# A change to a kernel

A Trainium2 kernel in raw Bass. Each change is traced through the code before it is run; then its result is given, and at the end why.

## The inputs

From the reference program:

~~~python
D_MODEL = 1024
BATCH = 1
SEQ = 256
DEPTH = 1
D_RNN = 1344
RNN_BLOCKS = 16
RNN_BLOCK_W = D_RNN // RNN_BLOCKS
RNN_CONV_W = 4
LRU_C = 8.0
N_HEADS = 16
N_KV = 4
HEAD_DIM = 64
GROUP = N_HEADS // N_KV
CMP_LEN = 32
CMP_STRIDE = 16
CMP_HIDDEN = 128
SEL_LEN = 64
N_SELECT = 16
WINDOW = 512
Q_BLOCK = 64
D_FF = 3 * D_MODEL
FFN_CONV_W = 3
EPS = 1e-6
NEG = -1e30
FORCE = 1e6
DEPTH_2 = 2
N_MIXERS = 4
N_HEADS_2 = D_MODEL // HEAD_DIM
ROPE_THETA = 10000.0
RMS_EPS = 1e-6
NEG_INF = -1e30
ATTN_QBLOCK = 128
MOBA_BLOCK = 256
MOBA_TOPK = 3
MOBA_QCHUNK = 32
MLA_HEADS = N_HEADS_2
MLA_Q_LORA = 3 * D_MODEL // 8
MLA_KV_LORA = D_MODEL // 4
MLA_NOPE = HEAD_DIM
MLA_ROPE = HEAD_DIM // 2
MLA_V = HEAD_DIM
DIL_GROUPS = ((128, 1), (512, 4), (2048, 16))
DIL_HEADS = N_HEADS_2
DIL_BLOCK = 128
SB_HEADS = N_HEADS_2
SB_QBLOCK = 128
D_FF_2 = ((8 * D_MODEL // 3 + 255) // 256) * 256
CONV_WIDTH = 3
_drawn_inputs = setup_inputs
def setup_inputs(seed=0):
    out = dict(first_inputs(seed))
    for name, value in second_inputs(seed + 1).items():
        if name != "x":
            out[name + "_2"] = value
    return out
def setup_inputs(seed=0):
    import zlib
    import numpy as np
    out = dict(_drawn_inputs(seed))
    spreads = {}
    factors = {'norm1_g': 5.21,
     'rg_b_a': 8.0,
     'rg_b_x': 8.0,
     'q_norm_g': 8.0,
     'k_cmp_norm_g': 8.0,
     'k_slc_norm_g': 8.0,
     'k_win_norm_g': 8.0,
     'cmp_pe_k': 8.0,
     'norm2_g': 3.007,
     'ffn_conv_b': 2.933,
     'norm_mix_2': 6.633,
     'norm_ffn_2': 3.029,
     'norm_final_2': 2.842,
     'b_q_norm_2': 8.0,
     'b_kv_norm_2': 8.0,
     'ffn_conv_b_2': 4.299}
    for name, (base, spread) in spreads.items():
        noise = np.random.default_rng([zlib.crc32(name.encode()), seed]).standard_normal(out[name].shape)
        drawn = base * np.exp(spread * noise) if base else spread * noise
        out[name] = jnp.asarray(drawn.astype(out[name].dtype))
    for name, factor in factors.items():
        out[name] = (out[name] * factor).astype(out[name].dtype)
    return out
~~~

## The kernel

This version passes the check below. Parts that the changes do not touch are left out, as marked.

~~~python
import collections
from contextlib import ExitStack
import numpy as np
import concourse.bass as bass
from concourse import mybir
F32 = mybir.dt.float32
F32R = mybir.dt.float32r
ALU = mybir.AluOpType
ACT = mybir.ActivationFunctionType
AX = mybir.AxisListType
P = 128
S = 256
TT = S // P
D = 1024
DT = D // P
D_RNN, RNN_BLOCKS = 1344, 16
BW = D_RNN // RNN_BLOCKS
RT = -(-D_RNN // P)
LRU_C = 8.0
NH, NKV, HD = 16, 4, 64
KVW = NKV * HD
CL, CS = 32, 16
NC = (S - CL) // CS + 1
FF0, FF2 = 3072, 2816
QL, KVL, ROPE = 384, 256, 32
# ... lines 26 to 29 left out
RING = 6
WIN = 124
# ... lines 32 to 41 left out
        rows = np.arange(BW) + (0, BW, P + half)[which]
# ... lines 43 to 56 left out
STAGES = [("kvc", 4), ("rgate", RT), ("w1", 4), ("rx", RT), ("g", 1), ("lru", -(-len(GATES) // 8)), ("k", 4), ("q", 8),
# ... lines 58 to 61 left out
BASE, N_CHUNKS = {}, 0
for _name, _n in STAGES:
    BASE[_name] = N_CHUNKS
    N_CHUNKS += _n
SIZE = dict(STAGES)
C2_ORDER = (3, 4, 5, 0, 1, 2)
QUERIES_AHEAD = 3
# ... lines 69 to 76 left out
UNITS = latent_units()
# ... lines 78 to 109 left out
def build(nc, weight_stream, small_in, x_in, out):
    with ExitStack() as ctx:
        def sb(name, shape, dt=F32):
            return ctx.enter_context(nc.sbuf_tensor(name, shape, dt))
        def sem(name):
            return ctx.enter_context(nc.semaphore(name))
# ... lines 116 to 128 left out
        bank = [ctx.enter_context(nc.psum_tensor(f"bank{i}", [P, 512], F32)) for i in range(8)]
# ... lines 130 to 133 left out
        def tiles(at, n, w=S):
            return arena[:, at:at + n * w].rearrange("p (k t) -> p k t", t=w)
        ident = par("ident")
# ... lines 137 to 156 left out
        q0 = tiles(14080, DT)
# ... lines 158 to 160 left out
        cmp_k = arena[:, 22272:22392].rearrange("p (v n) -> p v n", v=2)
# ... lines 162 to 165 left out
        cmp_p = arena[:, 8192:9216].rearrange("p (t h c) -> p t h c", t=TT, h=NH)
        probs0 = tiles(9216, 6, 384)
        cmp_s = arena[:, 11648:12128].rearrange("p (t h c) -> p t h c", t=TT, h=NH)
        cmp_pt = tiles(12288, 8, P)
        q1 = tiles(0, 8)
        k1 = arena[:, 2048:6144].rearrange("p (v k t) -> p v k t", v=2, k=8)
# ... lines 172 to 178 left out
        k2 = tiles(4096, NH)
        v2 = arena[:, 8192:10240].rearrange("p (t c) -> p t c", t=TT)
        probs_t2 = tiles(10240, 4, 384)
        probs2 = tiles(11776, 6, 384)
        c_raw = tiles(14336, 6)
# ... lines 184 to 216 left out
        chunk_used = sem("chunk_used")
# ... lines 218 to 269 left out
        inverse_ready = sem("inverse_sums_ready")
# ... lines 271 to 275 left out
        cmp_scores = sem("cmp_scores")
        cmp_shifted = sem("cmp_shifted")
        cmp_probs = sem("cmp_probs")
        cmp_turned = sem("cmp_turned")
        cmp_copied = sem("cmp_copied")
        cmp_scaled = sem("cmp_probs_scaled")
        mg_scaled = sem("merge_gates_scaled")
# ... lines 283 to 286 left out
        rope_done = sem("rope_done")
# ... lines 288 to 293 left out
        k2_ready = sem("mla_rotated_keys_spread")
# ... lines 295 to 322 left out
        def tile_read(eng, stage, i):
            who, n = TILE_OWNER[TILE0[stage] + i]
            eng.wait_ge(tile_free[who], n)
# ... lines 326 to 331 stand in the diff
            return (bank[3] if which == 0 else acc[3])[:, 0:S]
        def query_bank(h):
            return bank[{0: 2, 2: 6}.get(h, 3)][:, 0:S]
# ... lines 335 to 340 left out
        def product_done(eng, kind, i):
            last = units_of(kind, i)[-1]
            if last % 8 == 7:
                eng.wait_ge(chunk_used, BASE["ukq"] + last // 8 + 1)
# ... lines 345 to 347 left out
        def latent_splits():
            out, at = collections.defaultdict(list), -1
            for q in range(-SIZE["uv"], SIZE["ukq"]):
                kind, i, _ = UNITS[max(8 * q + 7, 0)]
                at = max(at + 1, 2 * i - 3 if kind == "k" else i - QUERIES_AHEAD)
# ... lines 353 to 361 stand in the diff
        GATED_BANKS = Banks((0, 1, 2), (3, 4), 5)
        LATER_BANKS = Banks((4, 5, 6), (0, 1), 2)
        O_TILE = [[k for k in range(DT)], [k for k in range(DT)], [(5 + k) % RT for k in range(DT)]]
# ... lines 365 to 371 stand in the diff
            if p < 3:
                eng.wait_ge(acc_done, 3 * (n - 1) + p + 1)
            else:
                eng.wait_ge(chunk_used, NORM_CHUNKS[n])
# ... lines 376 to 384 left out
        def lru_product_done(eng, t):
            if ends_lru_chunk(t):
                eng.wait_ge(chunk_used, BASE["lru"] + LRU_ENDS[t] // 8 + 1)
# ... lines 388 to 418 left out
        def _(pool):
# ... lines 420 to 428 left out
            nc.gpsimd.memset(cmp_p[:, :, :, :], 0.0).then_inc(cmp_zeroed, 1)
# ... lines 430 to 439 left out
            def branch_gate(i, t):
                h, branch = 2 * (i // 4) + i % 2, i // 2 % 2
# ... lines 442 to 447 stand in the diff
            mm = nc.tensor.matmul
            def split_product(out_ap, c, col, high, low, start, stop):
# ... lines 450 to 460 left out
            def chunk_here(c, turn=0):
                pe.wait_ge(low_ready, turn + c + 1)
# ... lines 463 to 495 left out
            def rows_of_bank(c, p, high, low, first, last):
                for m in (2 * p, 2 * p + 1):
                    ins = split_product(acc[p][:, (m % 2) * S:(m % 2 + 1) * S], c, m * P, high, low,
                                        first and m % 2 == 0, last)
                return ins
# ... lines 501 to 504 left out
            def projection_step(stage, k, high, low, h_wait, bank_free=None):
                chunk_here(BASE[stage] + k)
                h_wait(k)
                for p in (3, 1, 2, 0) if k == 0 and bank_free else range(4):
                    if k == 0 and bank_free:
                        bank_free(p)
                    ins = rows_of_bank(BASE[stage] + k, p, high(k), low(k), k == 0, False)
                ins.then_inc(chunk_used, 1)
            def projection_end(stage, high, low, h_wait):
# ... lines 514 to 516 left out
                for p in range(4):
                    for k in range(DT - LATE, DT):
                        ins = rows_of_bank(BASE[stage] + k, p, high(k), low(k), False, k == DT - 1)
                        if p == 3:
                            ins.then_inc(chunk_used, 1)
                    if p < 3:
                        ins.then_inc(acc_done, 1)
            def norm_sums(n):
# ... lines 525 to 528 left out
                for k in range(2):
                    ins = mm(every, ones.to_broadcast([P, P]), squares[:, k, :], start=k == 0, stop=k == 1)
                if n in (0, 2, 4):
                    for t in range(TT):
                        for k in range(2):
# ... lines 534 to 540 stand in the diff
                        pe.wait_ge(probs_ready, done + 2 * j - 1)
                    products = [(i, t) for i in (2 * j, 2 * j + 1) for t in range(TT)]
                    order = (0, 3, 1, 2) if rows else range(4)
                    seen = set()
                    for i, t in (products[m] for m in order):
                        if i not in seen:
                            ready(i)
                        part = slice(HD * (i % 2), HD * (i % 2 + 1)) if rows else slice(0, P)
# ... lines 549 to 563 left out
                def values(j):
                    output, first = j // per_output, j % per_output == 0
                    o = bank[use.output]
                    if first and output:
                        pe.wait_ge(r_low_ready, R_O[max(n - 1, 0)] + output)
                    if first and compressed:
                        compressed(output, o)
                        first = False
                    pe.wait_ge(even_copied, base + j + 1)
                    pe.wait_ge(odd_copied, base + j + 1)
                    even, odd = (probs_t[:, i % 4, :] for i in (2 * j, 2 * j + 1))
                    mm(o[0:HD, P:S], v(2 * j, 1), even[:, 2 * P:3 * P], start=first, stop=False, skip_group_check=True)
                    mm(o[HD:P, 0:S], v(2 * j + 1, 0), odd[:, 0:S], start=first, stop=False, skip_group_check=True)
                    mm(o[0:HD, 0:S], v(2 * j, 0), even[:, 0:S], start=False, stop=True, skip_group_check=True)
                    mm(o[HD:P, P:S], v(2 * j + 1, 1), odd[:, 2 * P:3 * P], start=False, stop=True,
                       skip_group_check=True).then_inc(pv_done, 1)
                for j in range(items + 3):
                    if j < items:
                        scores(j)
# ... lines 583 to 590 stand in the diff
                return lambda k: pe.wait_ge(r_low_ready, R_O[n] + k + 1)
            def turned_operands(n):
                return tuple(lambda k, r=r: r[:, O_TILE[n][k], :] for r in (r_high, r_low))
            OUTPUT_EARLY = 6
            def output_tile(i, some):
# ... lines 596 to 602 left out
                if DT - 1 in some:
                    ins.then_inc(chunk_used, 1)
            def even_steps(c):
                high, low = (r[:, :, :].rearrange("p k t -> p (k t)")[:, at:at + S]
# ... lines 607 to 752 left out
            for k in range(RT):
# ... lines 754 to 756 left out
                for p in (0, 3, 1, 2):
                    if k == 0 and p in (1, 2):
                        pe.wait_ge(acc_read, 4 * ACC_V + 2 + p)
                    ins = rows_of_bank(c, p, r_high[:, k, :], r_low[:, k, :], k == 0, k == RT - 1)
# ... lines 761 to 803 stand in the diff
                    output_tile(0, range(OUTPUT_EARLY))
            def compressed_values(output, o):
                at = output % 2 * P
                for t in range(TT):
# ... lines 808 to 813 stand in the diff
                      lambda i: None, merge_between, compressed_values)
# ... lines 815 to 819 left out
            pe.wait_ge(mg_scaled, 16)
            h_tiles = tuple(lambda k, r=r: r[:, k, :] for r in (h_high, h_low))
            z_wait = lambda k: pe.wait_ge(h_low_ready, H_Z + k + 1)
            for k in range(DT - LATE):
                projection_step("wo", k, *h_tiles, z_wait)
            projection_end("wo", *h_tiles, z_wait)
            feed_forward(0, ACC_FFN0)
            def values_all(stage, n_k, high, low, before=None, after=None, bank_read=None, inside=None):
                for k in range(n_k):
# ... lines 829 to 832 left out
                    for t in range(TT):
# ... lines 834 to 839 left out
                        if t == TT - 1:
                            ins.then_inc(chunk_used, 1)
# ... lines 842 to 848 left out
            def turn_rope(n):
                if n == 0:
                    pe.wait_ge(acc_read, 4 * ACC_V1 + 4)
                pe.wait_ge(rope_in_ready, n + 1)
                if n:
                    pe.wait_ge(rope_done, n)
                mm(bank[7][:, 0:S], par("rot64"), rope_in[:, n % 2, :], start=True, stop=True).then_inc(rope_turned, 1)
# ... lines 856 to 882 stand in the diff
                        if n == 2:
                            pe.wait_ge(rope_done, turned_keys)
                        else:
                            pe.wait_ge(keys_copied, turned_keys)
# ... lines 887 to 899 stand in the diff
            feed_forward(1, ACC_FFN1)
# ... lines 901 to 932 left out
            def latent_product(kind, i, out_ap, h0, parts):
                for n in units_of(kind, i):
                    part = UNITS[n][2]
# ... lines 936 to 951 left out
            def query_product(h):
# ... lines 953 to 956 left out
                if h > 2:
                    pe.wait_ge(q2_copied, h)
                    pe.wait_ge(rope_done, 17 + h)
# ... lines 960 to 962 left out
            def queries_and_keys(h):
                if h % 4 == 0:
                    pe.wait_ge(k2_ready, h // 4 + 1)
                pe.wait_ge(keys_copied, max(h // 2 + 1, 2 if h else 1))
# ... lines 967 to 975 stand in the diff
                    if j + 2 < DT:
                        key_product(j + 2)
                elif part == 1 and 2 * j + 1 + QUERIES_AHEAD < NH:
                    query_product(2 * j + 1 + QUERIES_AHEAD)
# ... lines 980 to 987 left out
            attention(3, NH // 2, lambda h, t: q2[:, h, t * P:(t + 1) * P], lambda h: k2[:, h, :],
                      lambda h, t: v2[:, t, h * HD:(h + 1) * HD], probs2, probs_t2, LATER_BANKS,
                      queries_keys_and_bank, next_products, rows=False)
# ... lines 991 to 1007 left out
        def _(act):
            fn = nc.scalar.activation
            def split_high(c, i=None, steps=2):
                if c >= N_CHUNKS:
                    return
                turn, turn_dma = (0, 0) if i is None else (3 * steps * i, 16 * (3 * steps // RAW) * i)
                act.wait_ge(chunk_loaded[c % RAW], turn_dma + 16 * (c // RAW + 1))
                if c >= RING:
                    act.wait_ge(chunk_used, turn + c - RING + 1)
                fn(w_high[:, c % RING, :], w_raw[:, c % RAW, :], ACT.Copy).then_inc(high_ready, 1)
            def stage(name, post, count=None):
# ... lines 1019 to 1052 left out
            def roots(n):
# ... lines 1054 to 1056 left out
                if n == 4:
                    ins = fn(eps_var, column, ACT.Identity, bias=eps_sq_col, scale=EPS / D)
# ... lines 1059 to 1065 stand in the diff
                    if i >= 6:
                        act.wait_ge(probs_turned, done + i - 5)
                    b, h = of(use.scores, i), i % NH
                    fn(probs[:, i % 6, 0:P], b[:, 0:P], ACT.Exp, bias=neg_max[:, h, 0:1], scale=-1.0,
                       accum_out=sums[:, 0, h:h + 1])
                    fn(probs[:, i % 6, P:3 * P], b[:, P:3 * P], ACT.Exp, bias=neg_max[:, h, 1:2], scale=-1.0,
                       accum_out=sums[:, 1, h:h + 1]).then_inc(probs_ready, 1)
                def output_high(j):
                    if j % per_output == per_output - 1:
                        act.wait_ge(pv_done, base + j + 1)
                        which = max(n - 1, 0)
                        fn(r_high[:, O_TILE[which][j // per_output], :], bank[use.output][:, 0:S],
                           ACT.Copy).then_inc(r_high_ready, 1)
                def copy_odd(j):
                    act.wait_ge(probs_turned, done + 2 * j + 2)
                    if j >= 2:
                        act.wait_ge(pv_done, base + j - 1)
                    fn(probs_t[:, (2 * j + 1) % 4, :], bank[use.turned[1]][:, 0:3 * P],
                       ACT.Copy).then_inc(odd_copied, 1)
                for j in range(items + 4):
                    if j >= 4:
                        output_high(j - 4)
# ... lines 1088 to 1101 stand in the diff
                def tap(name, row, j):
                    at = AT[name][0] + row * blocks
                    return small[:, at + j:at + j + 1] if isinstance(j, int) else small[:, bass.ds(j + at, 1)]
                def step(j, c, i=None):
                    turn, k = (0, 0) if i is None else (3 * SLOTS * i, SLOTS * i)
                    act.wait_ge(chunk_used, turn + c + 1)
# ... lines 1108 to 1151 left out
            def kvc(i):
                tile_read(act, "kvc", i)
                g = 4 * (i // 2) + 2 * (i % 2)
                for j in range(2):
                    rows = slice(HD * j, HD * (j + 1))
# ... lines 1157 to 1177 left out
            def rx(i):
# ... lines 1179 to 1196 left out
                if i == 9:
                    for j in range(2):
                        rows = slice(HD * j, HD * (j + 1))
# ... lines 1200 to 1213 left out
            def lru_gate(t, gate, m):
                lru_product_done(act, t)
                dst, bias = ((r_gate, "rba"), (i_gate, "rbx"))[gate]
# ... lines 1217 to 1260 left out
            for i in range(1, RT - 1):
                c = BASE["yr"] + i
                act.wait_ge(chunk_used, c + 1)
# ... lines 1264 to 1266 left out
            act.wait_ge(chunk_used, BASE["yr"] + RT)
            for p in (3, 2, 1, 0):
                read_acc(p, pieces(y_rnn, p).rearrange("p k t -> p (k t)"))
# ... lines 1270 to 1290 stand in the diff
            gates(3)
            def merged(i):
                act.wait_ge(z_ready, i + 1)
                fn(h_high[:, i, :], y_rnn[:, i, :], ACT.Copy).then_inc(h_high_ready, 1)
# ... lines 1295 to 1303 left out
            act.wait_ge(chunk_used, BASE["v1"] + SIZE["v1"])
# ... lines 1305 to 1307 left out
            def rope_operand(n):
                act.wait_ge(chunk_used, BASE["qk1"] + n + 1)
                if n >= 2:
                    act.wait_ge(rope_done, n - 1)
                fn(rope_in[:, n % 2, :], qk_bank(n), ACT.Copy,
                   scale=1.0 if n % 2 else HD ** -0.5).then_inc(rope_in_ready, 1)
                split_high(BASE["qk1"] + n + RING)
            for n in range(QK_AHEAD):
                rope_operand(n)
            def behind_block(j, part):
# ... lines 1318 to 1324 stand in the diff
                split_high(BASE[name] + k + RING)
            attention(2, NH // 2, probs1, probs_t1, LATER_BANKS, behind=behind_block)
            for k in range(3, DT - LATE):
                projection_split("wo1", k)
# ... lines 1329 to 1341 left out
            def latents_high(a, b):
# ... lines 1343 to 1353 stand in the diff
                if e < 5:
                    ins = fn(c_sq[:, e, :], c_raw[:, e, :], ACT.Square)
                    if e in (2, 4):
                        ins.then_inc(c_sq_ready, 1)
                split_high(BASE["c2"] + i + RING)
                if i == 1:
                    roots(4)
                    latent_root(1)
# ... lines 1362 to 1368 stand in the diff
                for j in range(2):
                    ins = fn(k2[0:HD, 2 * m + j, :], key_bank(m)[HD * j:HD * (j + 1), :], ACT.Copy)
                ins.then_inc(keys_copied, 1)
            def query_copy(h):
                product_done(act, "q", h)
                fn(q2[0:HD, h, :], query_bank(h)[0:HD, :], ACT.Copy, scale=(HD + ROPE) ** -0.5).then_inc(q2_copied, 1)
            for m in range(2):
# ... lines 1376 to 1395 stand in the diff
            late_splits(BASE["ffn2"], LATE)
# ... lines 1397 to 1418 left out
        def _(dve):
# ... lines 1420 to 1427 left out
            def split_low(c, i=None):
                if c >= N_CHUNKS:
                    return
                dve.wait_ge(high_ready, (0 if i is None else 3 * SLOTS * i) + c + 1)
                v.tensor_tensor(w_low[:, c % RING, :], w_raw[:, c % RAW, :], f(w_high[:, c % RING, :]),
                                ALU.subtract).then_inc(low_ready, 1)
            def stage(name, post, wait=True, count=None, then=None):
# ... lines 1435 to 1447 left out
            def low(dst, src, high, ready, n, done):
                dve.wait_ge(ready, n)
                v.tensor_tensor(dst, src, f(high), ALU.subtract).then_inc(done, 1)
# ... lines 1451 to 1481 left out
            def attention(n, items, probs_t, use, behind, odd_copies=False, per_output=1):
                done, base = NH * n, NH // 2 * n
                def row_max(i):
                    dve.wait_ge(scores_ready, done + i + 1)
                    b, h = of(use.scores, i), i % NH
                    v.tensor_tensor_reduce(out=b[:, 0:P], in0=b[:, 0:P], in1=par("mask", P, P), scale=-1.0,
                                           scalar=3.0e38, op0=ALU.add, op1=ALU.min, accum_out=neg_max[:, h, 0:1])
                    v.tensor_tensor_reduce(out=b[:, P:3 * P], in0=b[:, P:3 * P], in1=par("mask"), scale=-1.0,
                                           scalar=3.0e38, op0=ALU.add, op1=ALU.min,
                                           accum_out=neg_max[:, h, 1:2]).then_inc(max_ready, 1)
                def inverse_sums(j):
                    dve.wait_ge(probs_ready, done + 2 * j + 2)
                    heads = slice(2 * j % NH, 2 * j % NH + 2)
                    v.reciprocal(inv_sums[:, :, heads], sums[:, :, heads]).then_inc(inverse_ready, 1)
                def copy_turned(i):
                    dve.wait_ge(probs_turned, done + i + 1)
                    if i >= 4:
                        dve.wait_ge(pv_done, base + i // 2 - 1)
                    v.tensor_copy(probs_t[:, i % 4, :], bank[use.turned[i % 2]][:, 0:3 * P]).then_inc(
                        (even_copied, odd_copied)[i % 2], 1)
                def output_low(j):
                    if j % per_output == per_output - 1:
                        which, k = max(n - 1, 0), j // per_output
                        at = O_TILE[which][k]
                        low(r_low[:, at, :], bank[use.output][:, 0:S], r_high[:, at, :],
                            r_high_ready, R_O[which] + k + 1, r_low_ready)
                for j in range(items + 4):
                    if j >= 4:
                        output_low(j - 4)
                    for i in (2 * j, 2 * j + 1):
                        if j < items:
                            row_max(i)
                    if 1 <= j <= items:
                        inverse_sums(j - 1)
                    behind(j, 0)
                    if 2 <= j < items + 2:
                        copy_turned(2 * j - 4)
                        if odd_copies:
                            copy_turned(2 * j - 3)
                    behind(j, 1)
# ... lines 1522 to 1589 left out
            def window(which, groups):
                dve.wait_ge(kv2_ready, 2 * which + 2)
                dst = windows.rearrange("p (j n) -> p j n", n=WIN)[:, :, HD * which:HD * which + 60]
                dst = dst.rearrange("p j (c g) -> p g j c", g=NKV)
# ... lines 1594 to 1671 left out
            def heads(e):
# ... lines 1673 to 1677 left out
                if e < 4:
# ... lines 1679 to 1681 left out
                    for j in range(2):
                        rows = slice(HD * j, HD * (j + 1))
# ... lines 1684 to 1715 left out
            def normed_compressed():
                dve.wait_ge(head_spread, 1)
                for j in range(2):
                    rows = slice(HD * j, HD * (j + 1))
# ... lines 1720 to 1738 left out
            split_low(BASE["yr"] + RT - 1 + RING)
            def merge_scaled(i):
                dve.wait_ge(chunk_used, BASE["mg"] + i + 1)
                v.tensor_tensor(merge[:, i, :], mg_bank(i), rstd[:, :], ALU.mult).then_inc(mg_scaled, 1)
# ... lines 1743 to 1748 stand in the diff
            for t in range(TT):
                ins = v.tensor_tensor(cmp_s[:, t, :, :], src[:, t, :, 0:NC],
                                      masks[:, t, :].unsqueeze(1).to_broadcast([P, NH, NC]), ALU.add)
            link(ins)
            link(v.tensor_reduce(cmp_max, cmp_s, AX.X, ALU.max))
            for t in range(TT):
# ... lines 1755 to 1762 stand in the diff
            for t in range(TT):
# ... lines 1764 to 1766 left out
            for t in range(TT):
# ... lines 1768 to 1784 stand in the diff
            def merged(i):
# ... lines 1786 to 1788 left out
                v.tensor_tensor(y_rnn[:, i, :], merge[:, i, :], merge[:, 8 + i, :], ALU.add).then_inc(z_ready, 1)
# ... lines 1790 to 1802 left out
            stage("v1", lambda i: None)
            def rope(n):
                dve.wait_ge(rope_in_ready, n + 1)
                a, b = rope_a[:, n % 2, :], rope_b[:, n % 2, :]
# ... lines 1807 to 1830 stand in the diff
                rope(n)
            attention(2, NH // 2, probs_t1, LATER_BANKS, behind_block)
# ... lines 1833 to 1859 left out
            rows, other = slice(HD, HD + ROPE), slice(HD + ROPE, P)
# ... lines 1861 to 1880 left out
            dve.wait_ge(chunk_used, BASE["uv"] + SIZE["uv"])
            def values_out(p):
                v.tensor_copy(v2[:, p // 2, (p % 2) * 512:(p % 2 + 1) * 512], acc[p][:, :]).then_inc(acc_read, 1)
            def query_rope(h):
                product_done(dve, "q", h)
                v.scalar_tensor_tensor(q2[HD:P, h, :], query_bank(h)[HD:P, :], (HD + ROPE) ** -0.5,
                                       par("cs32")[HD:P, :], ALU.mult, ALU.mult).then_inc(rope_done, 1)
            values_out(2)
            query_rope(0)
            query_rope(1)
            values_out(0)
            values_out(1)
# ... lines 1893 to 1908 stand in the diff
            norm(5)
            late_splits(BASE["ffn2"], LATE)
            feed_forward(2)
            for n, (k, size) in enumerate(LAST_PIECES):
                acc_bank_done(dve, 6, k // 2)
                src = acc[k // 2][:, k % 2 * S:(k % 2 + size) * S].rearrange("p (k t) -> p k t", k=size)
                v.tensor_tensor(x[:, k:k + size, :], src, x[:, k:k + size, :], ALU.add).then_inc(acc_read, 1)
# ... lines 1916 to 2000 left out
def lay_out_small(a):
    out = np.zeros((P, N_SMALL), np.float32)
    def put(name, value):
        at, n = AT[name]
# ... lines 2005 to 2022 left out
    turned = np.cos(angles(ROPE))
# ... lines 2024 to 2027 left out
    for at in range(0, P, HD):
# ... lines 2029 to 2067 left out
~~~

## The check

Each version is built for the chip and then run in the instruction-level simulator with its race detector on. The run must end, and the outputs must be finite and agree with the reference within bounds. A version can fail by a data race, a semaphore race, a deadlock, NaN or inf, wrong values, a read of memory that it has not written, or a refusal by the build. The simulator fills memory that was never written with NaN and refuses most reads of bytes that still belong to an earlier tile. The race detector takes semaphore waits and drains, with what follows from them, as order. Queue order serves between TensorE's matmuls and transposes, except in the row-tile case below; on another engine it does not order a compute instruction's write after an earlier compute instruction's read, whatever the distance. It also counts as data races, when nothing orders them, two engines on one PSUM bank and 32-partition quadrant, reads included; two matmuls from different row tiles of one tiling mode into one bank and quadrant; and two Pool instructions in which different Q7 cores both read or both write the same 16 partitions, the cores being counted from each operand's start partition. A wait on an engine's compute instruction covers its earlier compute instructions. Most reads of SBUF or PSUM bytes last written under another tensor's name are refused, padding included.

## Change 1, to the kernel above

~~~diff
--- before.py
+++ after.py
@@ -326,6 +326,7 @@
         LATENTS = (3, 4, 0, 1, 2)
         MG_EARLY = 7
         MG_HALVES = 2 * (SIZE["mg"] - MG_EARLY)
+        GATE_SPLITS = {0: 4, 1: 5, 2: 6, 3: 7, 4: 8, 5: 9, 7: 10, 9: 11, 11: 12, 13: 13, 15: 14, 17: 15}
         def latent_sums(which):
             return (bank[2] if which == 0 else acc[2])[:, 0:2]
         def latent_spread(which):
@@ -353,9 +354,9 @@
                 out[at].append(BASE["ukq"] + q + RING)
             return out
         LATENT_SPLITS = latent_splits()
-        QK_AHEAD = 4
+        QK_AHEAD = 3
         def qk_bank(n):
-            return bank[min(n, QK_AHEAD - 1)][:, 0:S]
+            return bank[min(n, QK_AHEAD)][:, 0:S]
         class Banks:
             def __init__(self, scores, turned, output):
                 self.scores, self.turned, self.output = scores, turned, output
@@ -365,7 +366,7 @@
         def of(banks, i):
             return bank[banks[i % len(banks)]]
         def mg_bank(i):
-            return bank[{0: 1, 2: 6, 3: 5}.get(i, 7)][:, 0:S]
+            return bank[{0: 1, 2: 6, 3: 5}.get(i, 7 if i == 1 or i % 2 == 0 else 6)][:, 0:S]
         NORM_CHUNKS = [None, BASE["ffn0"], BASE["v1"], BASE["ffn1"], BASE["c2"], BASE["ffn2"], N_CHUNKS]
         ACC_OF_NORM = [None, ACC_WO, ACC_FFN0, ACC_WO1, ACC_FFN1, ACC_WO2, ACC_FFN2]
         def acc_bank_done(eng, n, p):
@@ -442,6 +443,11 @@
                 return nsa_gate[:, t, h, 1 + branch:2 + branch]
             scale_probs(0, NH, probs0, branch_gate)
             scale_probs(2, NH // 2, probs1, lambda i, t: 1.0)
+            pool.wait_ge(rope_done, 17)
+            for i in range(4):
+                nc.gpsimd.tensor_copy(k2[HD:P, 4 * i:4 * i + 4, :],
+                                      c_raw[HD:P, 5:6, :].to_broadcast([HD, 4, S])).then_inc(k2_ready, 1)
+                pool.wait_ge(k2_ready, i + 1)
             scale_probs(3, NH // 2, probs2, lambda i, t: 1.0)
         @block.tensor
         def _(pe):
@@ -534,7 +540,8 @@
                             ins = mm(column[:, t:t + 1], squares[:, k, t * P:(t + 1) * P], ones,
                                      start=k == 0, stop=k == 1)
                 ins.then_inc(sumsq_ready, 1)
-            def attention(n, items, q, k, v, probs, probs_t, use, ready, between, compressed=None, rows=True):
+            def attention(n, items, q, k, v, probs, probs_t, use, ready, between, compressed=None, rows=True,
+                          values_first=False):
                 done, base, per_output = NH * n, NH // 2 * n, 2 if compressed else 1
                 def scores(j):
                     if j:
@@ -583,8 +590,10 @@
                     between(j, 0)
                     if 2 <= j < items + 2:
                         turn(j - 2)
+                    if values_first and j >= 3:
+                        values(j - 3)
                     between(j, 1)
-                    if j >= 3:
+                    if j >= 3 and not values_first:
                         values(j - 3)
                     between(j, 2)
             def turned(n):
@@ -761,43 +770,48 @@
                 ins.then_inc(chunk_used, 1)
                 for e in SPREADS.get(k, ()):
                     spread_roots(e)
+            def compressed_scores(t, e):
+                dst = bank[0][:, (t * NH + 2 * e) * 16:(t * NH + 2 * e + 2) * 16]
+                return mm(dst.rearrange("p (h c) -> p h c", h=2)[:, :, 0:NC], q0[:, e, t * P:(t + 1) * P],
+                          cmp_k[:, :, e // 2:e // 2 + NKV * (NC - 1) + 1:NKV], start=True, stop=True)
             def merge_gates(i, halves=(0, 1)):
                 c = BASE["mg"] + i
                 if 0 in halves:
                     chunk_here(c)
                     if i >= 4:
-                        pe.wait_ge(mg_scaled, 2 if i == 4 else i)
+                        pe.wait_ge(mg_scaled, {4: 2, 5: 3}.get(i, i - 1))
                 b = mg_bank(i)
                 for half in halves:
                     for k in range(4 * half, 4 * half + 4):
                         ins = split_product(b, c, k * P, h_high[:, k, :], h_low[:, k, :], k == 0, k == DT - 1)
-                if 1 in halves:
-                    ins.then_inc(chunk_used, 1)
+                        if k == DT - 1:
+                            ins.then_inc(chunk_used, 1)
+                        if i in (3, 4):
+                            scored = compressed_scores(k % TT, DT // 2 * (i - 3) + k // TT)
+                            if (i, k) == (4, DT - 1):
+                                scored.then_inc(cmp_scores, 1)
             merge_gates(0)
             spread_roots(RT + 1)
             for i in (1, 2):
                 pe.wait_ge(acc_read, 4 * ACC_YR + i)
                 merge_gates(i)
             pe.wait_ge(head_normed, 1 + 12)
-            for t in range(TT):
-                for e in range(DT):
-                    dst = bank[0][:, (t * NH + 2 * e) * 16:(t * NH + 2 * e + 2) * 16]
-                    ins = mm(dst.rearrange("p (h c) -> p h c", h=2)[:, :, 0:NC], q0[:, e, t * P:(t + 1) * P],
-                             cmp_k[:, :, e // 2:e // 2 + NKV * (NC - 1) + 1:NKV], start=True, stop=True)
-            ins.then_inc(cmp_scores, 1)
             pe.wait_ge(acc_read, 4 * ACC_YR + 4)
             for i in (3, 4, 5, 6):
                 merge_gates(i)
-            pe.wait_ge(cmp_scaled, 1)
-            for i in range(8):
-                ins = nc.tensor.transpose(bank[3 + i // 4][:, (i % 4) * P:(i % 4 + 1) * P],
-                                          cmp_p[:, i // 4, 4 * (i % 4):4 * (i % 4) + 4, :]
-                                          .rearrange("p h c -> p (h c)"), ident)
-            ins.then_inc(cmp_turned, 1)
+            def turn_compressed():
+                pe.wait_ge(cmp_scaled, 1)
+                for i in range(8):
+                    ins = nc.tensor.transpose(bank[3 + i // 4][:, (i % 4) * P:(i % 4 + 1) * P],
+                                              cmp_p[:, i // 4, 4 * (i % 4):4 * (i % 4) + 4, :]
+                                              .rearrange("p h c -> p (h c)"), ident)
+                ins.then_inc(cmp_turned, 1)
             def merge_between(j, part):
                 if part == 0 and j < MG_HALVES:
                     merge_gates(MG_EARLY + j // 2, (j % 2,))
-                if part == 0 and j == 0:
+                if part == 1 and j == 0:
+                    turn_compressed()
+                if part == 0 and j == 2:
                     pe.wait_ge(cmp_copied, 2)
                 if part == 0 and j == MG_HALVES:
                     pe.wait_ge(probs_ready, 2 * NH)
@@ -808,6 +822,7 @@
                     mm(o[:, t * P:(t + 1) * P], cmp_v[:, output // 2, at:at + P], cmp_pt[:, 4 * t + output // 2, :],
                        start=t == 0, stop=False, skip_group_check=True)
             pe.wait_ge(keys_spread, 4)
+            pe.wait_ge(cmp_shifted, 1)
             attention(0, NH, lambda i, t: q0[:, i // 4, t * P:(t + 1) * P],
                       lambda i: k0[:, i // 2 % 2, i % 2, i // 8, :],
                       lambda i, t: v0[:, i // 2 % 2, t, i // 8 * HD:(i // 8 + 1) * HD], probs0, probs_t0, GATED_BANKS,
@@ -856,27 +871,22 @@
             def query_or_key(n):
                 c = BASE["qk1"] + n
                 chunk_here(c)
-                if n >= QK_AHEAD:
+                if n > QK_AHEAD:
                     pe.wait_ge(rope_in_ready, n)
                 for k in range(DT):
                     ins = split_product(qk_bank(n), c, k * P, h_high[:, k, :], h_low[:, k, :], k == 0, k == DT - 1)
+                    if n and k == DT // 2 - 1:
+                        turn_rope(n - 1)
                 ins.then_inc(chunk_used, 1)
             def next_queries_and_keys(j, part):
-                n = QK_AHEAD + 2 * j
-                if j < NH // 2:
-                    if part == 0:
-                        if j == 0:
-                            turn_rope(QK_AHEAD - 1)
-                        if n < SIZE["qk1"]:
-                            query_or_key(n)
-                    elif n < SIZE["qk1"]:
-                        if part == 1:
-                            turn_rope(n)
-                            query_or_key(n + 1)
-                        else:
-                            turn_rope(n + 1)
-                elif part == 0:
-                    projection_step("wo1", j - NH // 2, *turned_operands(1), turned(1), score_bank_free(2, 16))
+                n = QK_AHEAD + 2 * j + part
+                if j < NH // 2 - 1:
+                    if part < 2 and n < SIZE["qk1"]:
+                        query_or_key(n)
+                    if part == 2 and j == NH // 2 - 2:
+                        turn_rope(SIZE["qk1"] - 1)
+                else:
+                    projection_parts("wo1", j - NH // 2 + 1, part, *turned_operands(1), turned(1), score_bank_free(2, 16))
             def score_bank_free(n, turned_keys):
                 def free(p):
                     if p == 3:
@@ -887,13 +897,23 @@
                     else:
                         pe.wait_ge(probs_ready, NH * n + (16, 14, 15)[p])
                 return free
-            query_or_key(0)
-            for n in range(1, QK_AHEAD):
+            TAIL_PARTS = {(0, 0): [(1, 0), (1, 1)], (0, 1): [(3, 0), (3, 1)], (0, 2): [(3, 2), (1, 2)],
+                          (1, 0): [(2, 0), (2, 1)], (1, 1): [(2, 2), (0, 0)], (1, 2): [(0, 1), (0, 2)]}
+            def projection_parts(stage, j, part, high, low, h_wait, bank_free):
+                for p, k in TAIL_PARTS.get((j, part), ()):
+                    c = BASE[stage] + k
+                    chunk_here(c)
+                    h_wait(k)
+                    if k == 0:
+                        bank_free(p)
+                    ins = rows_of_bank(c, p, high(k), low(k), k == 0, False)
+                    if p == 0:
+                        ins.then_inc(chunk_used, 1)
+            for n in range(QK_AHEAD):
                 query_or_key(n)
-                turn_rope(n - 1)
-            attention(2, NH // 2, lambda h, t: q1[:, h // 2, t * P:(t + 1) * P], lambda h: k1[:, h % 2, h // 2, :],
+            attention(2, NH // 2, lambda h, t: q1[:, h // 2, t * P:(t + 1) * P], lambda h: k1[:, 0, h // 2, :],
                       lambda h, t: v1[:, t, h * HD:(h + 1) * HD], probs1, probs_t1, LATER_BANKS,
-                      lambda h: pe.wait_ge(rope_done, 2 * (h // 2) + 2), next_queries_and_keys)
+                      lambda h: pe.wait_ge(rope_done, 2 * (h // 2) + 2), next_queries_and_keys, values_first=True)
             for k in range(3, DT - LATE):
                 projection_step("wo1", k, *turned_operands(1), turned(1))
             projection_end("wo1", *turned_operands(1), turned(1))
@@ -967,9 +987,8 @@
                 pe.wait_ge(q2_copied, h + 1)
                 pe.wait_ge(rope_done, 17 + h + 1)
             def next_products(j, part):
-                if j >= NH // 2:
-                    if part == 0:
-                        projection_step("wo2", j - NH // 2, *turned_operands(2), turned(2), score_bank_free(3, 8))
+                if j >= NH // 2 - 1:
+                    projection_parts("wo2", j - NH // 2 + 1, part, *turned_operands(2), turned(2), score_bank_free(3, 8))
                 elif part == 0:
                     if 2 * j + QUERIES_AHEAD < NH:
                         query_product(2 * j + QUERIES_AHEAD)
@@ -1059,7 +1078,7 @@
                 if n in (0, 2):
                     ins = fn(std_col, column, ACT.Sqrt, bias=eps_col, scale=1.0 / D)
                 ins.then_inc(std_ready, 1)
-            def attention(n, items, probs, probs_t, use, behind_head=None, behind=None, odd_copies=True, per_output=1):
+            def attention(n, items, probs, probs_t, use, behind, odd_copies=True, per_output=1):
                 done, base = NH * n, NH // 2 * n
                 def exponents(i):
                     act.wait_ge(max_ready, done + i + 1)
@@ -1088,14 +1107,10 @@
                     if j < items:
                         for i in (2 * j, 2 * j + 1):
                             exponents(i)
-                            if behind_head:
-                                behind_head(i)
-                    if behind:
-                        behind(j, 0)
+                    behind(j, 0)
                     if odd_copies and 2 <= j < items + 2:
                         copy_odd(j - 2)
-                    if behind:
-                        behind(j, 1)
+                    behind(j, 1)
             def feed_forward(n):
                 base, s0, blocks, both = BASE[f"ffn{n}"], FFN_STEP0[n], FFN_BLOCKS[n], n == 0
                 func = ACT.Gelu_apprx_tanh if both else ACT.Gelu
@@ -1270,21 +1285,20 @@
             split_high(BASE["yr"] + RT - 1 + RING)
             for i in range(3):
                 split_high(BASE["mg"] + i + RING)
+            split_high(BASE["mg"] + 3 + RING)
             act.wait_ge(cmp_shifted, 1)
             act.wait_ge(cmp_zeroed, 1)
             fn(cmp_p[:, :, :, 0:NC], cmp_s, ACT.Exp).then_inc(cmp_probs, 1)
-            split_high(BASE["mg"] + 3 + RING)
-            for i in (4, 5, 6):
-                split_high(BASE["mg"] + i + RING)
-            act.wait_ge(cmp_turned, 1)
-            fn(cmp_pt[:, 0:4, :], bank[3][:, :], ACT.Copy).then_inc(cmp_copied, 1)
             def gates(i):
                 act.wait_ge(mg_scaled, 4 * i + 4)
                 fn(merge[:, 4 * i:4 * i + 4, :], merge[:, 4 * i:4 * i + 4, :], ACT.Sigmoid).then_inc(merge_gated, 1)
             def behind_gated(j, part):
                 if part == 0:
-                    if j % 2 and j < MG_HALVES:
-                        split_high(BASE["mg"] + MG_EARLY + j // 2 + RING)
+                    if j == 0:
+                        act.wait_ge(cmp_turned, 1)
+                        fn(cmp_pt[:, 0:4, :], bank[3][:, :], ACT.Copy).then_inc(cmp_copied, 1)
+                    if j in GATE_SPLITS:
+                        split_high(BASE["mg"] + GATE_SPLITS[j] + RING)
                     if NH <= j < NH + 3:
                         gates(j - NH)
             attention(0, NH, probs0, probs_t0, GATED_BANKS, behind=behind_gated, per_output=2)
@@ -1318,7 +1332,7 @@
                 n = QK_AHEAD + 2 * j + part
                 if n < SIZE["qk1"]:
                     rope_operand(n)
-                if part == 0 and NH // 2 <= j < NH // 2 + 3:
+                if part and NH // 2 <= j < NH // 2 + 3:
                     projection_split("wo1", j - NH // 2)
             def projection_split(name, k):
                 act.wait_ge(chunk_used, BASE[name] + k + 1)
@@ -1343,11 +1357,6 @@
                 for n in range(a, b):
                     act.wait_ge(c_normed, n + 1)
                     fn(r_high[:, LATENTS[n], :], c_norm[:, LATENTS[n], :], ACT.Copy).then_inc(latent_high, 1)
-            def spread_key(i):
-                if i == 0:
-                    act.wait_ge(rope_done, 17)
-                fn(k2[HD:P, 4 * i:4 * i + 4, :], c_raw[HD:P, 5:6, :].to_broadcast([HD, 4, S]),
-                   ACT.Copy).then_inc(k2_ready, 1)
             fn(stats[:, 6:7], eps_col, ACT.Sqrt)
             for i, e in enumerate(C2_ORDER):
                 tile_read(act, "c2", i)
@@ -1362,7 +1371,6 @@
                 if i == 3:
                     latents_high(0, 2)
             latent_root(0)
-            spread_key(0)
             latents_high(2, 5)
             def key_copy(m):
                 product_done(act, "k", m)
@@ -1376,20 +1384,18 @@
                 key_copy(m)
             for h in range(QUERIES_AHEAD):
                 query_copy(h)
-            def behind_exponents(i):
-                if i in (0, 2, 4):
-                    spread_key(1 + i // 2)
-                if i % 2 and i // 2 + 2 < DT:
-                    key_copy(i // 2 + 2)
+            def behind_latent(j, part):
+                i = 2 * j + part
                 if i + QUERIES_AHEAD < NH:
                     query_copy(i + QUERIES_AHEAD)
-                for c in LATENT_SPLITS[i]:
-                    split_high(c)
-            def behind_latent(j, part):
-                if part == 0 and NH // 2 <= j < NH // 2 + 3:
+                if part == 0 and j + 2 < DT:
+                    key_copy(j + 2)
+                if i < NH:
+                    for c in LATENT_SPLITS[i]:
+                        split_high(c)
+                if part and NH // 2 <= j < NH // 2 + 3:
                     projection_split("wo2", j - NH // 2)
-            attention(3, NH // 2, probs2, probs_t2, LATER_BANKS, behind_head=behind_exponents, behind=behind_latent,
-                      odd_copies=False)
+            attention(3, NH // 2, probs2, probs_t2, LATER_BANKS, behind=behind_latent, odd_copies=False)
             for k in range(3, DT - LATE):
                 projection_split("wo2", k)
             norm(5)
@@ -1743,6 +1749,9 @@
             for i in range(3):
                 merge_scaled(i)
                 split_low(BASE["mg"] + i + RING)
+            merge_scaled(3)
+            split_low(BASE["mg"] + 3 + RING)
+            merge_scaled(4)
             dve.wait_ge(cmp_scores, 1)
             src = bank[0][:, :].rearrange("p (t h c) -> p t h c", t=TT, h=NH)
             masks = par("cmpmask").rearrange("p (t c) -> p t c", t=TT)
@@ -1755,8 +1764,7 @@
                 ins = v.tensor_tensor(cmp_s[:, t, :, :], cmp_s[:, t, :, :],
                                       cmp_max[:, t, :].unsqueeze(2).to_broadcast([P, NH, NC]), ALU.subtract)
             ins.then_inc(cmp_shifted, 1)
-            merge_scaled(3)
-            split_low(BASE["mg"] + 3 + RING)
+            merge_scaled(5)
             dve.wait_ge(cmp_probs, 1)
             link(v.tensor_reduce(cmp_sum, cmp_p[:, :, :, 0:NC], AX.X, ALU.add))
             link(v.reciprocal(cmp_max, cmp_sum))
@@ -1768,17 +1776,17 @@
                 ins = v.tensor_tensor(cmp_p[:, t, :, 0:NC], cmp_p[:, t, :, 0:NC],
                                       cmp_sum[:, t, :].unsqueeze(2).to_broadcast([P, NH, NC]), ALU.mult)
             ins.then_inc(cmp_scaled, 1)
-            for i in (4, 5, 6):
-                merge_scaled(i)
-                split_low(BASE["mg"] + i + RING)
-            dve.wait_ge(cmp_turned, 1)
-            v.tensor_copy(cmp_pt[:, 4:8, :], bank[4][:, :].rearrange("p (a b) -> p a b", a=4)).then_inc(cmp_copied, 1)
+            merge_scaled(6)
             def behind_gated(j, part):
-                if j % 2 and j < MG_HALVES:
-                    if part == 0:
+                if part == 0:
+                    if j == 0:
+                        dve.wait_ge(cmp_turned, 1)
+                        v.tensor_copy(cmp_pt[:, 4:8, :], bank[4][:, :].rearrange("p (a b) -> p a b", a=4)).then_inc(
+                            cmp_copied, 1)
+                    if j % 2 and j < MG_HALVES:
                         merge_scaled(MG_EARLY + j // 2)
-                    else:
-                        split_low(BASE["mg"] + MG_EARLY + j // 2 + RING)
+                elif j in GATE_SPLITS:
+                    split_low(BASE["mg"] + GATE_SPLITS[j] + RING)
             attention(0, NH, probs_t0, GATED_BANKS, behind_gated, per_output=2)
             def merge_low(i):
                 low(h_low[:, i, :], y_rnn[:, i, :], h_high[:, i, :], h_high_ready, H_Z + i + 1, h_low_ready)
@@ -1807,24 +1815,15 @@
                 v.tensor_tensor(a, rope_in[:, n % 2, :], c64r, ALU.mult)
                 dve.wait_ge(rope_turned, n + 1)
                 link(v.tensor_tensor(b, bank[7][:, 0:S], s64r, ALU.mult))
-                if n % 2 == 0:
-                    ins = v.tensor_tensor(q1[:, n // 2, :], a, b, ALU.add)
-                else:
-                    for j in range(2):
-                        rows = slice(HD * j, HD * (j + 1))
-                        ins = v.tensor_tensor(k1[rows, j, n // 2, :], a[rows, :], b[rows, :], ALU.add)
-                ins.then_inc(rope_done, 1)
+                v.tensor_tensor((k1[:, 0, n // 2, :] if n % 2 else q1[:, n // 2, :]), a, b, ALU.add).then_inc(rope_done, 1)
                 split_low(BASE["qk1"] + n + RING)
             def projection_split(name, k):
                 dve.wait_ge(chunk_used, BASE[name] + k + 1)
                 split_low(BASE[name] + k + RING)
             def behind_block(j, part):
-                if j == 0 and part == 0:
-                    rope(QK_AHEAD - 1)
-                n = QK_AHEAD + 2 * j
-                if part and n < SIZE["qk1"]:
+                n = QK_AHEAD + 2 * j + part - 1
+                if n < SIZE["qk1"]:
                     rope(n)
-                    rope(n + 1)
                 if part and NH // 2 <= j < NH // 2 + 3:
                     projection_split("wo1", j - NH // 2)
             for n in range(QK_AHEAD - 1):
@@ -1893,16 +1892,14 @@
             query_rope(2)
             values_out(3)
             def behind_latent(j, part):
-                if part == 0:
-                    for i in (2 * j, 2 * j + 1):
-                        if i + QUERIES_AHEAD < NH:
-                            query_rope(i + QUERIES_AHEAD)
-                else:
-                    for i in (2 * j, 2 * j + 1):
-                        for c in LATENT_SPLITS[i - 1]:
-                            split_low(c)
-                    if NH // 2 <= j < NH // 2 + 3:
-                        projection_split("wo2", j - NH // 2)
+                i = 2 * j + part
+                if i + QUERIES_AHEAD < NH:
+                    query_rope(i + QUERIES_AHEAD)
+                if i < NH:
+                    for c in LATENT_SPLITS[i]:
+                        split_low(c)
+                if part and NH // 2 <= j < NH // 2 + 3:
+                    projection_split("wo2", j - NH // 2)
             attention(3, NH // 2, probs_t2, LATER_BANKS, behind_latent, odd_copies=True)
             for k in range(3, DT - LATE):
                 projection_split("wo2", k)
~~~

### Trace

1. Hunks in diff order.
   - `GATE_SPLITS` maps attention-0 trips to gate chunks; `QK_AHEAD` goes 4 to 3, `qk_bank` uses `min(n, QK_AHEAD)`; `mg_bank` alternates banks 7 and 6.
   - Pool takes over the four `k2[HD:P]` spreads with `k2_ready`.
   - PE attention gains `values_first`; compressed scores move inside gates 3 and 4; the compressed transposes move to trip 0 part 1; a `cmp_shifted` wait is added.
   - `turn_rope(n - 1)` moves inside `query_or_key(n)`; `projection_parts` replaces three projection steps for wo1 and wo2; `k1[:, 0]` holds both halves.
   - ACT and DVE move splits, copies and ropes to match.

2. Gate banks. Gates 0 to 7 sit in banks 1, 7, 6, 5, 7, 6, 7, 6. Reuse waits are `{4: 2, 5: 3}.get(i, i - 1)`. Gate 4 takes bank 7 from gate 1 and waits for 2; gate 5 takes bank 6 from gate 2 and waits for 3; gate 6 takes bank 7 from gate 4 and waits for 5; gate 15 takes bank 6 from gate 13 and waits for 14. Each value counts the read of the previous tenant. Attention 0 uses banks 0 to 5, so gates 7 onward are clear of it. Bank 5 held gate 3; gate 6's wait for 5 covers that read before values(0).

3. Compressed scores. Gate 3 yields t = 0, 1 for e = 0..3, gate 4 for e = 4..7: 16 products, as before. Each is a complete `start=True, stop=True` in bank 0, while the open gate sums sit in banks 5 and 7, so no `first_mm` clears an open group. The increment falls on the last, (4, 7). Are bank 0's scores overwritten by `scores(0)` before DVE reads them? `pe.wait_ge(cmp_shifted, 1)` comes first, and that signal follows the mask additions from bank 0 and, being later on DVE, `merge_scaled(0)`'s read of bank 1.

4. Can the compressed chain stall? DVE does merges 3 and 4, shifts, merge 5, waits `cmp_probs`, scales, then merge 6. ACT splits mg+3+RING, which needs gate 3 used, and then does the exponent. PE has issued gates 0 to 6 without needing `cmp_scaled`; gate 6 needs count 5, which precedes `cmp_scores`' consumer. In trip 0, PE does scores(0), half of gate 7 (needs 6, merge 5), then the transposes into banks 3 and 4. ACT and DVE copy them in their `j == 0`, part 0, after row maxima and exponents that need scores(0) only. PE waits `cmp_copied` 2 in trip 2 before `turn(0)` reuses those banks. No cycle.

5. Gate chunks. Chunks mg+0..mg+9 are split before the attention. Trip 0 splits mg+10, needed by gate 10 at PE trip 6; trip 5 splits mg+15 after gate 9, which ends at PE trip 5 part 0, and gate 15 starts at trip 16. Trip 17 handles gate 15, finished at PE trip 17. Numbers 4..15 ascend, so the `high_ready` and `low_ready` counts still mean the right chunk.

6. Rope pipeline. PE issues products 0, 1, 2 with turns 0 and 1 ahead. Trip 0 does 3 (turn 2) and 4 (turn 3); trip J does 2J+3 and 2J+4; trip 6 does 15 (turn 14) and, in part 2, turn 15. DVE ropes 0 and 1 ahead, then 2J+2 and 2J+3. ACT operands are 0..2 ahead, then 2J+3 and 2J+4. Product 2J+4 needs `rope_in_ready` 2J+4, which is ACT trip J part 0; its inner turn 2J+3 needs `rope_done` 2J+3, which is DVE trip J part 0. Both have their inputs from earlier PE work. scores(1) needs 4, reached in trip 0; scores(7) needs 16, reached with rope 15 in trip 6.

7. Do rope buffers race? `rope_in[n % 2]` is rewritten only after `rope_done` n-1, which follows rope n-2's reads and its matmul. `rope_a`/`rope_b` slot reuse by rope n+2 follows `rope_in_ready` n+3, which follows `rope_done` n+1. Bank 7 is rewritten only after `rope_done` n. Bank 3 is rewritten after `rope_in_ready` n for n > 3; n = 3 is its first tenant here. Banks 0, 1 and 2 are read before `rope_in_ready` 3, below what product 4 waits for, ahead of `turn(0)`.

8. `k1[:, 0]`. Head h reads slot h//2; `part` selects rows by i % 2. Formerly only rows j of slot j were written by rope, which fits row-sliced operands; the operand lines themselves are left out. DVE now writes all 128 rows, so both halves have a writer before `rope_done`.

9. `values_first`. values(j-3) needs output j-4 low, the first DVE act of trip j, after DVE trip j-1, whose last rope 2j+1 was turned in PE trip j-1 part 1. ACT is alike: its last operand is 2j+2, from product 2j+2. Closed.

10. `projection_parts`. The table gives p1, p3, p2 and p0 each k = 0, 1, 2 in order; chunk increments fall on p0 as 0, 1, 2. Last score heads: 13 in bank 5, 14 in bank 6, 15 in bank 4; waits 14, 15, 16 match. p1 starts after head 13's exponent in ACT trip 6. p3 waits `rope_done` 16 or `keys_copied` 8. Outputs 0..2 are low by DVE trip 6, in time for trip 7. The splits wait in trips 8 to 10 part 1, and all three increments are issued in trip 8.

11. Latent trips. Query 2j+3 waits for copies of 2j+2 from the previous trip's part 1; query 2j+4 waits for part 0 of this trip, on ACT and DVE alike. ACT copies key j+2 before the index-2j splits; could that key need those splits? With 3 units per query and 2 per key pair (384 and 256 rows), eight per chunk, and key/query order matching the copies, key 2 falls in chunk 2. Two uv chunks would put chunk 4 at index 0, first needed about trip 2. The unit builder is left out, so the count is inferred from the sizes. Key indices 2i-3 also fall after the new copy at 2i-4.

12. Pool spread. Output and input both start at partition 64, SBUF only, legal for GpSimd. The Trainium skill warns that consecutive Pool instructions do not bar cores from each other; `pool.wait_ge(k2_ready, i + 1)` follows every copy, the last included. Against `scale_probs(2, ...)`, `rope_done` 17 comes after attention 2 consumed the probabilities. The same wait was ACT's guard for c_raw. PE's `k2_ready` waits, h // 4 + 1, match four increments from one engine. `k2` ends at 8192 where `v2` starts; earlier users of 4096..8192 are partly left out, though `k1`'s reads precede c2.

13. The riskiest new access is Pool's write of `k2[HD:P]`, closed by `rope_done` 17 and the per-copy waits; next is the moved transposes into banks 3 and 4, closed by `cmp_copied` 2 at trip 2. No step reached a failure. The forecast is a pass, with the residue in the left-out unit order and arena users.

Verdict before the run: it passes the check (chance of passing: 82 in 100).

### Result

The version passed the check. It also gave the right result on a Trainium2 chip.

## Why change 1 passed

A near version failed with a data race:

~~~text
RaceCondition: Serialization hazard (Pool instruction with Q7 core 0 reading SBUF partitions 64-79 then Pool instruction with Q7 core 4 reading SBUF partitions 64-79): the earlier instruction is Pool instruction #110 and engine Pool is only synchronized with Pool instructions through #107 when the current instruction issues; two Q7 cores both reading, or both writing, the same 16 SBUF partitions at the same time can corrupt data and hang the Pool engine (seen on trn2 hardware). Make the Pool engine wait for the earlier instruction's completion before it issues the current one.
Earlier instruction:
[cut]
~~~

From that version to this one:

~~~diff
--- before.py
+++ after.py
@@ -448,4 +448,5 @@
                 nc.gpsimd.tensor_copy(k2[HD:P, 4 * i:4 * i + 4, :],
                                       c_raw[HD:P, 5:6, :].to_broadcast([HD, 4, S])).then_inc(k2_ready, 1)
+                pool.wait_ge(k2_ready, i + 1)
             scale_probs(3, NH // 2, probs2, lambda i, t: 1.0)
         @block.tensor
~~~

The place that could most easily have broken is the new Pool loop. It copies into `k2[HD:P, ...]` from `c_raw[HD:P, 5:6, :]`, operands that start at partition 64. Since cores are counted from the operand's start partition, core 0 handles partitions 64-79 there. `scale_probs(3, NH // 2, probs2, ...)` follows on the same engine; its body is left out, but the message shows core 4 reading 64-79 in the later instruction, which fits a start of 0.

The message states the rule: two cores both reading the same 16 partitions must be separated by a wait for completion. The Trainium skill's GPSIMD page says that consecutive Pool instructions are no barrier between cores.

The line that holds is `pool.wait_ge(k2_ready, i + 1)`, the only line that differs. Without it, Pool was synchronized only through #107 when it issued an instruction after #110. Likely these are the first and the fourth copy: head 0's scores need `k2_ready` 1 through `h // 4 + 1`, and the exponents that `scale_probs(3)` probably awaits would carry back only that first copy. With the line, the trip at `i = 3` waits for all four increments before `scale_probs(3)` begins. The version also gave the right result on a chip.

The trace in hindsight. The forecast was right. Step 12 decided it: it named the Pool rule and `pool.wait_ge(k2_ready, i + 1)` after every copy, "the last included". It did not say which pair needs that last wait: a copy starting at partition 64 and `scale_probs(3)`.

Step 9 is false at one trip. It says rope 2j+1 is "turned in PE trip j-1 part 1". At j = 7 that is rope 15, turned in part 2 of trip 6, because product 16 does not exist. It still precedes values(4) in trip 7.

Step 11 rested on inferred unit counts, and steps 8 and 12 partly on left-out lines. The result settles those doubts for this version.

To carry over. When copies on a partial partition range move to Pool, count the Q7 cores from each operand's start partition, and check that Pool waits for the last such copy before its next instruction with a different start.
